# A change to a kernel

A Trainium2 kernel in raw Bass. Each change is traced through the code before it is run; then its result is given, and at the end why.

## The inputs

From the reference program:

~~~python
D_MODEL = 2048
BATCH = 1
SEQ = 512
DEPTH = 1
GRID_W = 64
CTX_LEN = 256
MLA_HEADS = 6
MLA_NOPE = 128
MLA_ROPE = 64
MLA_V = 128
MLA_Q_LORA = 512
MLA_KV_LORA = 256
ML_HEADS = 4
ML_DH = 192
ML_CHUNK = 64
ML_CONV = 3
NA_HEADS = 4
NA_DH = 128
NA_KR = 8
NA_KC = 16
D_FF = 256 * ((8 * D_MODEL // 3 + 255) // 256)
FFN_CONV = 3
ROPE_BASE = 10000.0
EPS = 1e-6
Q_BLOCK = 128
N_MOD = 6
MLA_W = MLA_HEADS * MLA_V
ML_W = ML_HEADS * ML_DH
NA_W = NA_HEADS * NA_DH
D_MIX = MLA_W + ML_W + NA_W
IN_SIZES = (MLA_Q_LORA, MLA_KV_LORA, MLA_ROPE, ML_W, ML_W, ML_W, ML_W, 2 * ML_HEADS, 2 * ML_HEADS, NA_W, NA_W, NA_W)
D_IN = sum(IN_SIZES)
IN_OFFSETS = tuple(sum(IN_SIZES[:i + 1]) for i in range(len(IN_SIZES) - 1))
kernel_name = 'hybrid_mla_mlstm_natten_convffn_dit'
_drawn_inputs = setup_inputs
def setup_inputs(seed: int = 0) -> dict:
    key = jax.random.key(seed)
    ks = jax.random.split(key, 25)
    f32 = jnp.float32
    L = DEPTH
    def nrm(i, shape, scale):
        return jax.random.normal(ks[i], shape, f32) * scale
    return {
        'x': nrm(0, (BATCH, SEQ, D_MODEL), 1.0),
        'c': nrm(1, (BATCH, D_MODEL), 1.0),
        'ctx': nrm(2, (BATCH, CTX_LEN, D_MODEL), 1.0),
        'c_ctx': nrm(3, (D_MODEL,), 1.0),
        'ada_w': nrm(4, (L, D_MODEL, N_MOD * D_MODEL), 0.5 * D_MODEL ** -0.5),
        'ada_b': nrm(5, (L, N_MOD * D_MODEL), 0.02),
        'norm1_g': 1.0 + nrm(6, (L, D_MODEL), 0.02),
        'norm2_g': 1.0 + nrm(7, (L, D_MODEL), 0.02),
        'w_in': nrm(8, (L, D_MODEL, D_IN), D_MODEL ** -0.5),
        'mla_q_norm': 1.0 + nrm(9, (L, MLA_Q_LORA), 0.02),
        'mla_kv_norm': 1.0 + nrm(10, (L, MLA_KV_LORA), 0.02),
        'mla_w_uq': nrm(11, (L, MLA_Q_LORA, MLA_HEADS * (MLA_NOPE + MLA_ROPE)), MLA_Q_LORA ** -0.5),
        'mla_w_uk': nrm(12, (L, MLA_KV_LORA, MLA_HEADS * MLA_NOPE), MLA_KV_LORA ** -0.5),
        'mla_w_uv': nrm(13, (L, MLA_KV_LORA, MLA_HEADS * MLA_V), MLA_KV_LORA ** -0.5),
        'ml_conv_w': nrm(14, (L, ML_CONV, 2 * ML_W), ML_CONV ** -0.5),
        'ml_conv_b': nrm(15, (L, 2 * ML_W), 0.02),
        'ml_i_bias': nrm(16, (L, 2, ML_HEADS), 0.1),
        'ml_f_bias': jnp.linspace(3.0, 6.0, ML_HEADS, dtype=f32) + nrm(17, (L, 2, ML_HEADS), 0.1),
        'na_rpb': nrm(18, (L, NA_HEADS, 2 * NA_KR - 1, 2 * NA_KC - 1), 0.1),
        'w_out': nrm(19, (L, D_MIX, D_MODEL), D_MIX ** -0.5),
        'ffn_w_up': nrm(20, (L, D_MODEL, 2 * D_FF), D_MODEL ** -0.5),
        'ffn_conv_w': nrm(21, (L, FFN_CONV, 2 * D_FF), FFN_CONV ** -0.5),
        'ffn_conv_b': nrm(22, (L, 2 * D_FF), 0.02),
        'ffn_w_down': nrm(23, (L, D_FF, D_MODEL), D_FF ** -0.5),
        'final_norm_g': 1.0 + nrm(24, (D_MODEL,), 0.02),
    }
def setup_inputs(seed=0):
    import zlib
    import numpy as np
    out = dict(_drawn_inputs(seed))
    spreads = {}
    factors = {'ctx': 3.367,
     'ada_b': 2.983,
     'norm1_g': 8.0,
     'norm2_g': 8.0,
     'mla_q_norm': 8.0,
     'mla_kv_norm': 8.0,
     'mla_w_uq': 3.843,
     'mla_w_uk': 4.146,
     'ml_conv_w': 2.955,
     'ml_conv_b': 64.0,
     'ml_i_bias': 28.896,
     'na_rpb': 8.0,
     'ffn_conv_b': 8.0,
     'final_norm_g': 8.212}
    for name, (base, spread) in spreads.items():
        noise = np.random.default_rng([zlib.crc32(name.encode()), seed]).standard_normal(out[name].shape)
        drawn = base * np.exp(spread * noise) if base else spread * noise
        out[name] = __import__('jax').numpy.asarray(drawn.astype(out[name].dtype))
    for name, factor in factors.items():
        out[name] = (out[name] * factor).astype(out[name].dtype)
    return out
~~~

## The kernel

This version passes the check below. Parts that the changes do not touch are left out, as marked.

~~~python
from contextlib import ExitStack
import concourse.bass as bass
from concourse import mybir
F32 = mybir.dt.float32
F32R = mybir.dt.float32r
ACT = mybir.ActivationFunctionType
ALU = mybir.AluOpType
AX_X = mybir.AxisListType.X
P = 128
DM, SEQ, CTX = 2048, 512, 256
TOK = SEQ + CTX
KT = DM // P
GRID_W = 64
ROWS = SEQ // GRID_W
MLA_H, NOPE, ROPE, MLA_V, Q_LORA, KV_LORA = 6, 128, 64, 128, 512, 256
# ... lines 16 to 57 left out
CONVS = [u for u, kind in enumerate(KINDS) if kind == "conv"]
VU = [u for u, kind in enumerate(KINDS) if kind == "value"]
# ... lines 60 to 68 left out
    def at(self, name, shape, offset, dt=F32):
# ... lines 70 to 80 left out
def build_program(nc, A, out):
    outer = ExitStack()
    with outer:
        def sb(name, shape, dt=F32, ctx=outer):
            return ctx.enter_context(nc.sbuf_tensor(name, shape, dt))
        def ps(name, shape, ctx):
            return ctx.enter_context(nc.psum_tensor(name, shape, F32))
        def sem(name):
            return outer.enter_context(nc.semaphore(name))
# ... lines 90 to 98 left out
        gfcol = sb("gfcol", [P, KT])
# ... lines 100 to 120 left out
        ends = stage_front(nc, A, sb, ps, front_sem, sem, proj, vtok, ones, eps, mod, bias_ada, g1col, g2col, gfcol, sc_ffn, lat)
        stage_mix(nc, A, sb, ps, sem, proj, vtok, mix, ones, eps, front, spent, ends, lat, early)
        stage_tail(nc, A, out, ground, ps, sem, ones, eps, mod, sc_ffn, gfcol, early)
def stage_front(nc, A, sb, ps, sem, pool_sem, proj, vtok, ones, eps, mod, bias_ada, g1col, g2col, gfcol, sc_ffn, lat):
# ... lines 125 to 129 left out
    with ExitStack() as ctx:
# ... lines 131 to 153 left out
        ssum, rstd = flat0[:, 0:TOK], flat0[:, TOK:2 * TOK]
# ... lines 155 to 170 left out
        rt = sem("n_root_done")
        rs = sem("n_rstd_done")
# ... lines 173 to 198 left out
        stored = [sem(f"i_stored{s}") for s in range(2)]
# ... lines 200 to 208 left out
        slot_free, done, last = [], [0, 0], [None, None]
        for e in range(NI):
# ... lines 211 to 213 left out
            else:
                done[e % 2] += 1
                last[e % 2] = (stored[e % 2], 16 * done[e % 2])
        ends += [(v_st, 16 * len(VU))] + [(stored[s], 16 * done[s]) for s in range(2)]
        with nc.Block() as block:
# ... lines 219 to 255 left out
            def _(pool):
# ... lines 257 to 261 left out
                pool.dma_start(gfcol[:, :], A["normf"]).then_inc(c_ld, 16)
# ... lines 263 to 283 left out
            def split_hi(act, u, s, i):
# ... lines 285 to 287 left out
                nc.scalar.activation(w_hi[s][:, :, :], raw[s][:, :, :], ACT.Copy).then_inc(hi_ok, 1)
            def store(act, e, slot, row, width):
                act.wait_ge(ev_ok, e + 1)
                act.dma_start(proj[bass.ds(row, P), 0:width], st[slot][:, 0:width]).then_inc(stored[slot], 16)
# ... lines 292 to 295 left out
            def take(act, u):
# ... lines 297 to 299 left out
                if KINDS[u] == "conv":
# ... lines 301 to 303 left out
                    nc.scalar.activation(st[slot][:, 0:w], pt[s][:, 0:w], ACT.Identity, bias=cw[:, c, 3:4],
                                         scale=cw[:, c, 1:2]).then_inc(mid_ok, 1)
                else:
                    nc.scalar.activation(st[slot][:, 0:w], pt[s][:, 0:w], ACT.Sigmoid if KINDS[u] == "gate" else ACT.Copy
                                         ).then_inc(ps_ok[s], 1)
            def give(act, u):
                s, slot, w = u % 2, (u + NF) % 2, width_of(u)
                if u - 1 in VU:
# ... lines 312 to 315 left out
                    nc.scalar.activation(vs[:, :, :].rearrange("p k c -> p (k c)"),
                                         px[:, 2 * (n % 2):2 * (n % 2) + 2, :].rearrange("p a c -> p (a c)")[:, 0:TOK],
                                         ACT.Copy).then_inc(vt_ok, 1)
# ... lines 319 to 327 left out
                act.dma_start(proj[row_at(u):row_at(u) + P, 0:w], st[slot][:, 0:w]).then_inc(stored[slot], 16)
            def first_out(act, e, n):
# ... lines 330 to 333 left out
                if e >= 2:
                    act.wait_ge(stored[e % 2], 16 * (e // 2))
                t = st[e % 2]
                if n < 2:
                    nc.scalar.activation(t[:, :], pt[n][:, 0:TOK], ACT.Copy).then_inc(ev_ok, 1)
                elif n < NFB:
                    nc.scalar.activation(t[:, 0:SEQ], px[:, n - 2, :], ACT.Copy).then_inc(half_ok, 1)
                    nc.scalar.activation(t[:, SEQ:TOK], pt[n - 2][:, TOK:1024], ACT.Copy).then_inc(ev_ok, 1)
                    act.wait_ge(half_ok, n - 1)
                else:
                    nc.scalar.activation(t[:, 0:SEQ], px[:, 2, :], ACT.Copy).then_inc(ev_ok, 1)
                store(act, e, e % 2, (n if n < NFB else NB) * P, TOK if n < NFB else SEQ)
            @block.scalar
            def _(act):
# ... lines 348 to 358 left out
                nc.scalar.activation(rstd[:, 0:SEQ], px[:, 0, :], ACT.Sqrt, bias=eps[:, 0:1],
                                     scale=1.0 / DM).then_inc(rt, 1)
                nc.scalar.activation(rstd[:, SEQ:TOK], px[:, 1, 0:CTX], ACT.Sqrt, bias=eps[:, 0:1],
                                     scale=1.0 / DM).then_inc(rt, 1)
                act.wait_ge(acc_ok, KT)
                for j in range(KT):
# ... lines 365 to 367 left out
                    nc.scalar.activation(st[j % 2][:, 0:2 * P], px[:, 3, 0:2 * P], ACT.Copy).then_inc(row_ok, 1)
# ... lines 369 to 371 left out
                    nc.scalar.activation(wf_hi[:, j % 3, :, :], wf[:, j % 3, :, :], ACT.Copy).then_inc(wfh, 1)
                    act.wait_ge(fl, 2 * (j + 1))
                    nc.scalar.activation(hn_hi[:, j, :], x32(j), ACT.Copy).then_inc(hh, 1)
                split_hi(act, 0, 0, 0)
                act.wait_ge(tr, KT)
                for e, n in enumerate(ORDER):
                    first_out(act, e, n)
                def ada_copy(r):
# ... lines 380 to 382 left out
                    nc.scalar.activation(rows_sb.rearrange("p (a c) -> p a c", a=2), px[:, 0:2, :],
                                         ACT.Copy).then_inc(rows_ok, 1)
                act.wait_ge(pro_mm, KT)
                split_hi(act, 1, 1, 0)
                for u in range(REST):
                    if u == REST - 1:
                        act.wait_ge(mod_ok, 2)
                        act.wait_ge(lat["q_ld"], 16)
                        for k in range(Q_LORA // P):
                            nc.scalar.activation(lat["qg"][:, k, :], lat["ql"][:, k, :], ACT.Copy, scale=lat["gq"][:, k:k + 1]
# ... lines 393 to 407 left out
            def ada_step(dve, k, g):
# ... lines 409 to 413 left out
                if isinstance(k, int) and k == 0:
                    nc.vector.tensor_scalar(acc[g], ada[g % 2], col, None, ALU.mult).then_inc(ada_ok, 1)
                else:
                    nc.vector.scalar_tensor_tensor(acc[g], ada[g % 2], col, acc[g], ALU.mult, ALU.add).then_inc(ada_ok, 1)
            @block.vector
            def _(dve):
# ... lines 420 to 426 left out
                dve.wait_ge(rt, 1)
                nc.vector.reciprocal(rstd[:, 0:SEQ], rstd[:, 0:SEQ]).then_inc(rs, 1)
                dve.wait_ge(rt, 2)
                nc.vector.reciprocal(rstd[:, SEQ:TOK], rstd[:, SEQ:TOK]).then_inc(rs, 1)
                dve.wait_ge(rs, 2)
                def normed(k):
                    nc.vector.tensor_tensor(x32(k), x32(k), rstd, ALU.mult).then_inc(xn, 1)
                normed(0)
                dve.wait_ge(c_ld, 128)
                for j in range(KT):
# ... lines 437 to 443 left out
                    nc.vector.tensor_scalar(scl[:, j, :], mod[:, KT + j, :], 1.0, g1col[:, j:j + 1], ALU.add,
                                            ALU.mult).then_inc(md, 1)
                    dve.wait_ge(md, 3 * j + 3)
                    dve.wait_ge(xn, j + 1)
                    for n, (a, b) in enumerate(((0, SEQ), (SEQ, TOK))):
                        nc.vector.tensor_scalar(x32(j, a, b), x32(j, a, b), scl[:, j, n:n + 1], mod[:, j, n:n + 1],
                                                ALU.mult, ALU.add).then_inc(fl, 1)
# ... lines 451 to 464 left out
                def outer_taps(u):
# ... lines 466 to 471 left out
                    for w in (0, 2):
                        for n, (a, b) in enumerate(spans):
                            to, frm = (slice(a + 1, b), slice(a, b - 1)) if w == 0 else (slice(a, b - 1), slice(a + 1, b))
                            y = st[slot][:, to]
                            ins = nc.vector.scalar_tensor_tensor(y, pt[s][:, frm], cw[:, c, w:w + 1], y, ALU.mult, ALU.add)
# ... lines 477 to 505 left out
                nc.vector.scalar_tensor_tensor(sc_ffn[:, :], mod[:, 4 * KT:5 * KT, 0], 1.0, g2col[:, :], ALU.add,
                                               ALU.mult).then_inc(mod_ok, 1)
# ... lines 508 to 513 left out
            def product(pe, i, s, both):
# ... lines 515 to 520 left out
                for k in range(KT):
                    for n, (w, x) in enumerate(((w_hi, hn_hi), (w_hi, hn_lo), (w_lo, hn_hi))):
# ... lines 523 to 527 left out
            def first_products(pe, k, part):
                pe.wait_ge(hl, k + 1)
                pe.wait_ge(wfl, k + 1)
                if k == 0:
                    pe.wait_ge(rt, 2)
                for e, t in tuple(enumerate(ORDER))[part]:
                    lat = pt[t][:, 0:SEQ] if t < 2 else px[:, t - 2, :]
                    for n, (w, x) in enumerate(((wf_hi, hn_hi), (wf_hi, hn_lo), (wf_lo, hn_hi))):
# ... lines 536 to 677 left out
def stage_mla(nc, A, arena, ps, sem, proj, ones, eps, ident, rqs, rows_st, front, spent, ends, ml, lat):
# ... lines 679 to 709 left out
    rt = sem("a_root_done")
    rs = sem("a_rstd_done")
# ... lines 712 to 733 left out
    with ExitStack() as c2:
# ... lines 735 to 737 left out
        with nc.Block() as block:
# ... lines 739 to 778 left out
            def _(act):
# ... lines 780 to 783 left out
                def read(j):
                    kind, n = JOBS[j]
                    act.wait_ge(up, j + 1)
                    if kind == "qn":
                        nc.scalar.activation(q_n[:, n, :], pj[j % 2][:, 0:SEQ], ACT.Copy).then_inc(ev[j % 2], 1)
                    elif kind == "kn":
                        nc.scalar.activation(k_n[:, n, :], pj[j % 2][:, 0:TOK], ACT.Copy).then_inc(ev[j % 2], 1)
                    else:
                        half = MLA_H * MLA_V // 2
                        nc.scalar.activation(v[:, n, :].rearrange("p (a c) -> p a c", a=2),
                                             pj[j % 2][:, :].rearrange("p (a c) -> p a c", a=2)[:, :, 0:half],
                                             ACT.Copy).then_inc(ev[j % 2], 1)
                for j, (kind, n) in enumerate(JOBS):
                    if j == 2:
                        act.wait_ge(ss_ok, 1)
                        nc.scalar.activation(rqs[:, :], sum_ps[0][:, 0:QT], ACT.Sqrt, bias=eps[:, 0:1],
                                             scale=1.0 / Q_LORA).then_inc(rt, 1)
                        act.wait_ge(ss_ok, 2)
                        nc.scalar.activation(rk[:, :], sum_ps[1][:, 0:TOK], ACT.Sqrt, bias=eps[:, 0:1],
                                             scale=1.0 / KV_LORA).then_inc(rt, 1)
                    if kind != "qr":
                        read(j)
                    if j == 2:
                        act.wait_ge(abs_ok, 1)
                        nc.scalar.activation(E, E, ACT.Exp, scale=-1.0).then_inc(exp_ok, 1)
# ... lines 809 to 811 left out
                    if (kind, n) == ("v", 0):
                        act.wait_ge(r_ld, 160)
                        act.wait_ge(m_ok, 1)
                        nc.scalar.activation(emr[0:4, :], M[0:4, CTX:TOK], ACT.Exp, scale=-1.0).then_inc(em_ok, 1)
                    if (kind, n) == ("v", 1):
                        nc.scalar.activation(emr[32:36, :], M[32:36, CTX:TOK][:, ::-1], ACT.Exp, scale=-1.0).then_inc(em_ok, 1)
            @block.vector
            def _(dve):
# ... lines 820 to 832 left out
                nc.vector.scalar_tensor_tensor(E, GF, -1.0, GF, ALU.mult, ALU.max).then_inc(abs_ok, 1)
                then(nc.vector.tensor_scalar(GI, GI, gb[:, 0:1], None, ALU.add))
                dve.wait_ge(rt, 1)
                nc.vector.reciprocal(rqs[:, :], rqs[:, :]).then_inc(rs, 1)
                dve.wait_ge(rs, 1)
                nc.vector.tensor_scalar(rqs[:, :], rqs[:, :], MLA_SCALE, None, ALU.mult).then_inc(rs, 1)
                dve.wait_ge(rt, 2)
                nc.vector.reciprocal(rk[:, :], rk[:, :]).then_inc(rs, 1)
                dve.wait_ge(rs, 3)
                dve.wait_ge(exp_ok, 1)
                nc.vector.tensor_scalar(U1, E, 1.0, None, ALU.add).then_inc(onep_ok, 1)
                for n in range(KK):
                    nc.vector.scalar_tensor_tensor(kl[:, n, :], kl[:, n, :], gk[:, n:n + 1], rk[:, :], ALU.mult,
                                                   ALU.mult).then_inc(nk_ok, 1)
# ... lines 847 to 849 left out
                then(nc.vector.reciprocal(M, M))
                then(nc.vector.tensor_tensor(L, L, E, ALU.mult))
                then(nc.vector.tensor_tensor(L, L, M, ALU.mult))
                then(nc.vector.scalar_tensor_tensor(E, U1, 0.0, E, ALU.is_equal, ALU.mult))
# ... lines 854 to 856 left out
                for i in range(PAIR):
                    j = MLA_H + i
                    dve.wait_ge(up, j + 1)
                    nc.vector.tensor_tensor(q_r[:, i, :], pj[j % 2][:, 0:SEQ], rope[:, 0, 0:SEQ], ALU.mult).then_inc(rp, 1)
                    nc.vector.tensor_tensor(t1[:, 0:SEQ], pj[j % 2][:, 512:512 + SEQ], rope[:, 1, 0:SEQ],
                                            ALU.mult).then_inc(ev[j % 2], 1)
# ... lines 863 to 866 left out
                nc.vector.tensor_tensor(k_r[:, :], kr[0][:, :], rope[:, 0, :], ALU.mult).then_inc(rp, 1)
                nc.vector.tensor_tensor(t1[:, :], kr[1][:, :], rope[:, 1, :], ALU.mult).then_inc(rp, 1)
# ... lines 869 to 879 left out
                then(nc.vector.tensor_tensor_scan(B, E, LS, 0.0, ALU.mult, ALU.add))
# ... lines 881 to 904 left out
            def _(pe):
                for j, (kind, n) in enumerate(JOBS):
# ... lines 907 to 955 left out
def stage_heads(nc, A, arena, ps, sem, proj, vtok, mix, ident, ones, rqs, rows_st, mla, ml, na, early):
    with ExitStack() as ctx:
        banks = ps("m_banks", [P, 8, SEQ], ctx)
        def bank(a, n=1):
# ... lines 960 to 985 left out
        with nc.Block() as block:
            @block.sync
            def _(sp):
# ... lines 989 to 1023 left out
                sp.wait_ge(one.stored[0], 16 * (MLA_H // 2))
                sp.wait_ge(one.stored[1], 16 * (MLA_H // 2))
# ... lines 1026 to 1028 left out
                sp.wait_ge(two.stored, 16 * ML_H)
# ... lines 1030 to 1089 left out
            def _(act):
                def head_out(h):
                    if h >= 2:
                        act.wait_ge(one.stored[h % 2], 16 * (h // 2))
                    nc.scalar.activation(one.o[h % 2][:, :], bank(6), ACT.Copy).then_inc(one.oe_ok, 1)
                    act.wait_ge(one.oe_ok, h + 1)
                    act.dma_start(mix[h * P:(h + 1) * P, :], one.o[h % 2][:, :]).then_inc(one.stored[h % 2], 16)
# ... lines 1097 to 1100 left out
                for n in range(2):
                    act.wait_ge(one.stored[n], 16 * (MLA_H // 2))
                def head_high(h):
                    if h == 0:
                        act.wait_ge(two.hg_ok, 2 * ML_H)
                    nc.scalar.activation(x_hi[:, LOADED + h, :], bank(2), ACT.Copy).then_inc(three.oe_ok, 1)
                def after(u):
                    if u == 10:
                        act.wait_ge(early["w_ld"], 16)
                        nc.scalar.activation(w_hi[:, :, :], w_raw[:, :, :], ACT.Copy).then_inc(early["hi_ok"], 1)
                    if u >= 11:
                        for k in range(3 * (u - 11), min(3 * (u - 11) + 3, LOADED)):
# ... lines 1113 to 1116 left out
                            nc.scalar.activation(x_hi[:, k, :], x_raw[:, k, :], ACT.Copy).then_inc(early["mh_ok"], 1)
# ... lines 1118 to 1120 left out
def softmax(nc, arena, at, sem, tag, heads, score, v, scale, bias, ident, lag, s_ps, t_ps, o_ps):
# ... lines 1122 to 1126 left out
    pn = [arena.at(f"{tag}_normed{n}", [P, TOK], at + 3072 * n) for n in range(lag)]
# ... lines 1128 to 1130 left out
    mx, nm, rsum, rinv = (arena.at(f"{tag}_{n}", [P, UNITS], at + 96 * i) for i, n in enumerate(("max", "negmax", "sum", "inv")))
# ... lines 1132 to 1149 left out
    f.stored = None if bias else [sem(f"{tag}_stored{n}") for n in range(2)]
    def tensor(pe, drain=None, after=None, ready=None):
# ... lines 1152 to 1162 left out
        for u in range(UNITS + lag):
# ... lines 1164 to 1173 left out
            if u >= lag:
# ... lines 1175 to 1179 left out
                for k in range(KEYT):
                    mm = nc.tensor.transpose(t_ps[:, k * P:(k + 1) * P], pn[w % lag][:, k * P:(k + 1) * P], ident[:, :])
# ... lines 1182 to 1186 left out
    def vector(dve, after=None, head_low=None):
# ... lines 1188 to 1194 left out
        def inverse(u):
            dve.wait_ge(e_ok, u + 1)
            nc.vector.reciprocal(rinv[:, u:u + 1], rsum[:, u:u + 1]).then_inc(r_ok, 1)
# ... lines 1198 to 1200 left out
        for u in range(UNITS + lag):
            if u < UNITS:
                dve.wait_ge(s_ok, u + 1)
                if bias:
                    if u >= 2:
                        dve.wait_ge(e_ok, u - 1)
                    nc.vector.scalar_tensor_tensor(sc[u % 2][:, 0:SEQ], s_ps[u % 2][:, 0:SEQ], scale,
                                                   bias(u // QT, u % QT), ALU.mult, ALU.add).then_inc(mx_ok, 1)
                    nc.vector.tensor_scalar(sc[u % 2][:, SEQ:TOK], s_ps[u % 2][:, SEQ:TOK], scale, None,
                                            ALU.mult).then_inc(b_ok, 1)
# ... lines 1211 to 1214 left out
                else:
                    nc.vector.tensor_reduce(mx[:, u:u + 1], s_ps[u % 2][:, 0:TOK], AX_X, ALU.max).then_inc(mx_ok, 1)
                    dve.wait_ge(mx_ok, u + 1)
                    nc.vector.tensor_scalar(nm[:, u:u + 1], mx[:, u:u + 1], scale(u % QT), -1.0, ALU.mult,
                                            ALU.mult).then_inc(nm_ok, 1)
# ... lines 1220 to 1232 left out
    def gpsimd(pool, after=None):
        for u in range(UNITS):
# ... lines 1235 to 1237 left out
            nc.gpsimd.tensor_scalar(pn[u % lag][:, :], pr[u % lag][:, :], rinv[:, u:u + 1], None, ALU.mult).then_inc(n_ok, 1)
            if after:
                after(u)
    def scalar(act, head_out, drain=None, after=None):
        def turned(w):
# ... lines 1243 to 1246 left out
            nc.scalar.activation(pT[h % 2][:, 0:4, t * P:(t + 1) * P],
                                 t_ps[:, 0:4 * P].rearrange("p (k q) -> p k q", q=P), ACT.Copy).then_inc(ta_ok, 1)
# ... lines 1249 to 1257 left out
        for u in range(UNITS + lag):
            if lag == 3 and u >= lag:
                turn_and_out(u)
            if u < UNITS:
# ... lines 1262 to 1264 left out
                src, k = (sc[u % 2][:, :], 1.0) if bias else (s_ps[u % 2][:, 0:TOK], scale(u % QT))
                nc.scalar.activation(pr[u % lag][:, :], src, ACT.Exp, bias=nm[:, u:u + 1], scale=k,
# ... lines 1267 to 1276 left out
def mlstm(nc, arena, sem, ml, bank, ident, ones):
# ... lines 1278 to 1314 left out
    stored = f.stored = sem("g_stored")
# ... lines 1316 to 1319 left out
        at = 0
# ... lines 1321 to 1328 left out
    def put(sp, h, mix):
        sp.wait_ge(hg_ok, 2 * (h + 1))
        r = MLA_H * MLA_V + h * ML_D
        sp.dma_start(mix[r:r + ML_D, :].rearrange("(a p) t -> p a t", p=HALF), ho[:, :, :]).then_inc(stored, 16)
    def added(pool, h):
        if h >= 1:
            pool.wait_ge(stored, 16 * h)
# ... lines 1336 to 1338 left out
    def gated(pool, h):
        for n in range(2):
            pool.wait_ge(ha_ok, 2 * h + n + 1)
            nc.gpsimd.tensor_tensor(ho[:, n, :], ho[:, n, :], og[:, 2 * h + n, :], ALU.mult).then_inc(hg_ok, 1)
# ... lines 1343 to 1372 left out
        at = 0
# ... lines 1374 to 1378 left out
    def scalar(act):
        def read_sums(h):
# ... lines 1381 to 1383 left out
            for d in range(2):
                for n in range(2):
                    nc.scalar.activation(num[:, 2 * d + n, :], o_ps[d][n], ACT.Copy).then_inc(oe_ok, 1)
# ... lines 1387 to 1392 left out
    def floors(dve, h):
# ... lines 1394 to 1396 left out
        for d in range(2):
# ... lines 1398 to 1400 left out
            nc.vector.scalar_tensor_tensor(dinv[DEN, d, :], num[DEN, 2 * d, :], -1.0, emb[DEN, ML_H * d + h, :],
                                           ALU.mult, ALU.max).then_inc(d_ok, 1)
# ... lines 1403 to 1405 left out
    def invert(dve, h, d):
        dve.wait_ge(d_ok, 4 * h + 3 + d)
        nc.vector.reciprocal(dinv[DEN, d, :], dinv[DEN, d, :]).then_inc(i_ok, 1)
    def invert_columns(dve):
        dve.wait_ge(cd_ok, 1)
        nc.vector.reciprocal(rcol[:, :], b_ps[:, 0:2 * QT]).then_inc(ci_ok, 1)
        dve.wait_ge(ci_ok, 1)
        for d in range(2):
            for t in range(QT):
                n = QT * d + t
                ins = nc.vector.tensor_scalar(dinv[:, d, t * P:(t + 1) * P], ident[:, :], rcol[:, n:n + 1], None, ALU.mult)
            ins.then_inc(i_ok, 1)
    def scaled(dve, h, d):
        dve.wait_ge(bc_ok, 2 * h + d + 1)
        dve.wait_ge(oe_ok, 4 * (h + 1))
        for n in range(2):
            a = num[0:HALF, 2 * d + n, :]
            nc.vector.tensor_tensor(a, a, b_ps[0:HALF, :], ALU.mult).then_inc(h_ok, 1)
    def vector(dve):
        def products(n):
# ... lines 1426 to 1428 left out
            if st >= QT:
                both = ring[s][:, :].rearrange("p (d t) -> p d t", d=2)
                nc.vector.scalar_tensor_tensor(both, s_ps[n % 3].unsqueeze(1).to_broadcast([P, 2, SEQ]), ML_SCALE,
                                               both, ALU.mult, ALU.mult).then_inc(a_ok, 1)
                return
            w1, w0 = lat_widths(st)
            for dst, frm in ((slice(0, w1), slice(0, w1)), (slice(w1, w1 + w0), slice(st * P, SEQ))):
                nc.vector.scalar_tensor_tensor(ring[s][:, dst], s_ps[n % 3][:, frm], ML_SCALE, ring[s][:, dst], ALU.mult,
                                               ALU.mult).then_inc(a_ok, 1)
        for n in range(UNITS):
            products(n)
            h, i = n // KEYT - 1, n % KEYT
            if h >= 0:
                if i == 0:
                    floors(dve, h)
                elif i < 3:
                    invert(dve, h, i - 1)
                elif i < 5:
                    scaled(dve, h, i - 3)
    def finish(dve, u):
# ... lines 1449 to 1453 left out
        elif u < 4:
            scaled(dve, h, u - 2)
# ... lines 1456 to 1514 left out
def stage_tail(nc, A, out, ground, ps, sem, ones, eps, mod, sc_ffn, gfcol, early):
# ... lines 1516 to 1521 left out
    with ExitStack() as ctx:
# ... lines 1523 to 1537 left out
        t4 = [ground.at(f"f_t4_{n}", [P, w, SEQ // 2], at) for n, (w, at) in enumerate(((2, 11776), (2, 208512), (4, 138880)))]
# ... lines 1539 to 1544 left out
        u_hi, u_lo, u_raw = ([[ground.at(f"f_u_{n}{b}_{j}", [P, SEQ], at + skip, kind) for j, at in enumerate(u_at[b])] for b in range(2)]
# ... lines 1546 to 1548 left out
        rstd = ssum[:, :]
# ... lines 1550 to 1553 left out
        pn = [ps(f"f_pn{n}", [P, SEQ], ctx) for n in range(2)]
# ... lines 1555 to 1560 left out
        rt = sem("f_root_done")
        rs = sem("f_rstd_done")
# ... lines 1563 to 1565 left out
        w_ld = [early["w_ld"], sem("f_w_loaded1")]
        hi_ok, lo_ok = early["hi_ok"], early["lo_ok"]
        mm_ok = sem("f_mm_done")
        mid_ok = sem("f_conv_middle")
        left_ok = sem("f_conv_left")
        ev_ok = sem("f_psum_read")
        gate_ok = sem("f_gate_silu")
        u_ok = sem("f_u_full")
# ... lines 1574 to 1579 stand in the diff
        th_ok = sem("f_form_hi_done")
        tl_ok = sem("f_form_lo_done")
        sd_ok = sem("f_shift_step_done")
        sl = [sem(f"f_block_loaded{n}") for n in range(2)]
        bs_ok = sem("f_block_summed")
        bh_ok = sem("f_block_hi_done")
        bl_ok = sem("f_block_lo_done")
        pq_ok = sem("f_part_done")
# ... lines 1588 to 1596 left out
        stored = sem("f_stored")
        F0 = KT
        HALF_T = SEQ // 2
        EARLY, LATE = slice(0, HALF_T), slice(HALF_T, SEQ)
        SUM_AT = 4
        def item(n):
            k, at = n % KT, EARLY if n < KT else LATE
            return k, at, h[:, k, at]
        bank = [[pt[0], pt[1], pb[0]], [pb[1], pf[0], pf[1]]]
# ... lines 1606 to 1626 left out
        def form(q, k):
            if q == 0:
                return x_hi[:, k, EARLY], x_lo[:, k, EARLY]
            if q in (1, 2):
                return t_hi[q - 1][:, k, :], t_lo[q - 1][:, k, :]
            if q == 3:
                return x_hi[:, HK + k, EARLY], x_lo[:, HK + k, EARLY]
            if q == 4:
                return t3[:, k, LATE], t3[:, k, EARLY]
            if q == 5:
                return x_hi[:, HK + k, LATE], x_lo[:, HK + k, LATE]
            return x_hi[:, k, LATE], x_lo[:, k, LATE]
# ... lines 1639 to 1646 left out
        with nc.Block() as block:
# ... lines 1648 to 1652 left out
            def _(sp):
# ... lines 1654 to 1707 left out
                sp.dma_start(h[:, 0:4, :], hd[:, 0:4, :]).then_inc(h_ld[0], 16)
                load_down(0, 2, 0)
                sp.wait_ge(u_first[2], 16 * (GT - 8))
                sp.dma_start(h[:, 4:KT, :], hd[:, 4:KT, :]).then_inc(h_ld[1], 16)
                put_u(last + PLAIN, 1)
                load_down(0, 3, 1)
                for g in range(GROUPS):
                    with sp.Fori(2 if g == 0 else 0, KT // 2) as m:
# ... lines 1716 to 1725 stand in the diff
                    pool.wait_ge(ev_ok, m + 1)
                    pool.dma_start(hd[:, m, :], h[:, m, :]).then_inc(h_st[max(0, m - KT + 3)], 16)
                def get_u(g, a, b, signal):
                    for j in range(a, b):
                        pool.dma_start(u_raw[g % 2][j][:, :], ud[GT * g + j, :, :]).then_inc(signal, 16)
                def kept(tiles):
                    for n in range(2):
                        pool.wait_ge(u_st[n], 16 * ((tiles + 1 - n) // 2))
# ... lines 1734 to 1738 left out
                get_u(0, 4, 8, u_first[1])
                pool.wait_ge(pq_ok, 7 * last + 6)
                get_u(0, 8, GT, u_first[2])
                kept(2 * GT)
                pool.wait_ge(pq_ok, 7 * PAIRS)
                get_u(1, 0, GT, u_ld[1])
                for g in range(2, GROUPS):
# ... lines 1746 to 1751 stand in the diff
                    act.wait_ge(mm_ok, t - 1)
                nc.scalar.activation(w_hi[s][:, 0:kt, :], raw[s][:, 0:kt, :], ACT.Copy).then_inc(hi_ok, 1)
            def square(act, t, n, m, s):
                act.wait_ge(ev_ok, t + 1)
                if positive(n - 1):
                    act.wait_ge(acc, n)
                nc.scalar.activation(sq[s], h[:, bass.ds(m, 1), :].rearrange("p a t -> p (a t)"),
# ... lines 1759 to 1763 left out
            def root(act, n, at):
                act.wait_ge(ss_ok, n)
                nc.scalar.activation(rstd[:, at], pn[(n - 1) % 2][:, 0:HALF_T], ACT.Sqrt, bias=eps[:, 0:1],
                                     scale=1.0 / DM).then_inc(rt, 1)
            def block_high(act, i, q, par, r):
# ... lines 1769 to 1778 left out
                nc.scalar.activation(slot_of(w_hi, q), source(par, q), ACT.Copy).then_inc(bh_ok, 1)
            def part_copy(act, i, q, par):
                act.wait_ge(pq_ok, 7 * i + q + 1)
                to, at, frm, turn = {0: (0, EARLY, 0, 1), 1: (1, LATE, 2, 2), 2: (0, LATE, 0, 1), 6: (1, EARLY, 0, 2)}[q]
                if positive(i) and q < 6:
                    act.wait_ge(cv_ok, 2 * (i - 1) + turn)
                nc.scalar.activation(c[to][:, at], bank[par][frm][:, 0:HALF_T], ACT.Copy).then_inc(ra_ok, 1)
            def block_middle(act, i, s):
# ... lines 1787 to 1794 left out
                nc.scalar.activation(y[s][:, :], c[s][:, :], ACT.Identity, bias=conv[:, col, 3:4].rearrange("p a b -> p (a b)"),
                                     scale=conv[:, col, 1:2].rearrange("p a b -> p (a b)")).then_inc(mid_ok, 1)
            def gate(act, done):
                act.wait_ge(*done)
                nc.scalar.activation(y[0][:, :], y[0][:, :], ACT.Silu).then_inc(gate_ok, 1)
            def u_high(act, g, j):
# ... lines 1801 to 1804 left out
                nc.scalar.activation(u_hi[g % 2][j][:, :], u_raw[g % 2][j][:, :], ACT.Copy).then_inc(uh_ok, 1)
            def form_high(act, q, k):
                if q == 1:
                    act.wait_ge(ts_ok, k + 1)
                    to, frm, shift = t_hi[0][:, k, :], h[:, k, LATE], None
                elif q == 2:
                    act.wait_ge(ts_ok, summed_by(2, k))
                    to, frm, shift = t_hi[1][:, k, :], h[:, HK + k, LATE], mod[:, 3 * KT + HK + k, 0:1]
                elif q == 4:
                    act.wait_ge(ts_ok, summed_by(4, k))
                    act.wait_ge(tl_ok, k + 1)
                    to, frm, shift = t3[:, k, LATE], h[:, k, EARLY], shd[:, k:k + 1]
                else:
                    act.wait_ge(ts_ok, summed_by(6, k))
                    to, frm, shift = x_hi[:, k, LATE], fourth(k), None
                if shift is None:
                    nc.scalar.activation(to, frm, ACT.Copy).then_inc(th_ok, 1)
# ... lines 1822 to 1827 left out
            def middle(act, n, s):
# ... lines 1829 to 1832 left out
                nc.scalar.activation(y[s][:, :], (pt if n else pf)[s][:, :], ACT.Identity, bias=conv[:, 2 * n + s, 3:4],
                                     scale=conv[:, 2 * n + s, 1:2]).then_inc(mid_ok, 1)
            @block.scalar
            def _(act):
                def out_pair(i):
                    split_hi(act, 2 * i + 1, 1, i, KT)
                    square(act, 2 * i, 2 * i, 2 * i, 0)
                    split_hi(act, 2 * i + 2, 0, i + 1, KT)
                    square(act, 2 * i + 1, 2 * i + 1, 2 * i + 1, 1)
                out_pair(0)
# ... lines 1843 to 1855 stand in the diff
                square_half(act, KT - 2, LATE, (ev_ok, KT - 1), KT - 2)
                for n in range(2, 8):
                    high(act, n)
                square_half(act, KT - 1, LATE, (ev_ok, KT), KT - 1)
                for n in range(8, 12):
                    high(act, n)
                root(act, 2, LATE)
                for n in range(12, KT):
# ... lines 1864 to 1866 left out
                nc.scalar.activation(w_hi[0][:, :, :], raw[0][:, :, :], ACT.Copy).then_inc(hi_ok, 1)
                act.wait_ge(mm_ok, F0)
                for n in range(KT, 2 * KT):
                    high(act, n)
                    if n == KT + HK:
                        act.wait_ge(w_ld[1], 16 * (KT // 2 + 2))
                        nc.scalar.activation(w_hi[1][:, :, :], raw[1][:, :, :], ACT.Copy).then_inc(hi_ok, 1)
# ... lines 1874 to 1919 left out
                def closing(i, par, r):
# ... lines 1921 to 1924 left out
                    else:
                        act.wait_ge(w_ld[0], 16 * (D0 // 2 + 1))
                        act.wait_ge(bl_ok, 7 * PAIRS)
                        nc.scalar.activation(down_hi[:, :, :], raw[0][:, 0:GT, :], ACT.Copy).then_inc(hi_ok, 1)
# ... lines 1929 to 1962 left out
                    else:
                        for m in range(KT // 2):
                            down_pair(m)
                            if m >= 1:
                                for j in range(2 * m - 2, min(2 * m, GT)):
                                    u_high(act, g + 1, j)
                split_hi(act, t + KT - 1, 1, i + KT // 2 - 1, GT)
                nc.scalar.activation(warm[:, :], eps[:, :], ACT.Sqrt)
# ... lines 1971 to 1979 stand in the diff
                    dve.wait_ge(mm_ok, t - 1)
                nc.vector.tensor_tensor(w_lo[s][:, 0:kt, :], raw[s][:, 0:kt, :], w_hi[s][:, 0:kt, :].bitcast(F32),
                                        ALU.subtract).then_inc(lo_ok, 1)
            def split_lo_into(dve, t, to, frm, high):
                dve.wait_ge(hi_ok, t)
                nc.vector.tensor_tensor(to[:, :, :], frm[:, :, :], high[:, :, :].bitcast(F32), ALU.subtract).then_inc(lo_ok, 1)
            def outer(dve, n, s):
# ... lines 1987 to 1989 left out
                nc.vector.scalar_tensor_tensor(y[s][:, 1:SEQ], src[:, 0:SEQ - 1], conv[:, 2 * n + s, 0:1], y[s][:, 1:SEQ],
                                               ALU.mult, ALU.add).then_inc(left_ok, 1)
                dve.wait_ge(left_ok, 2 * n + s + 1)
                nc.vector.scalar_tensor_tensor(y[s][:, 0:SEQ - 1], src[:, 1:SEQ], conv[:, 2 * n + s, 2:3], y[s][:, 0:SEQ - 1],
                                               ALU.mult, ALU.add).then_inc(ev_ok, 1)
            def block_outer(dve, i, s):
# ... lines 1996 to 1998 left out
                nc.vector.scalar_tensor_tensor(y[s][:, 1:SEQ], c[s][:, 0:SEQ - 1], conv[:, col, 0:1].rearrange(
                    "p a b -> p (a b)"), y[s][:, 1:SEQ], ALU.mult, ALU.add).then_inc(cl_ok, 1)
                dve.wait_ge(cl_ok, 2 * i + s + 1)
                nc.vector.scalar_tensor_tensor(y[s][:, 0:SEQ - 1], c[s][:, 1:SEQ], conv[:, col, 2:3].rearrange(
                    "p a b -> p (a b)"), y[s][:, 0:SEQ - 1], ALU.mult, ALU.add).then_inc(cv_ok, 1)
            def times(dve, n, par, stores, done):
                dve.wait_ge(gate_ok, n + 1)
                dve.wait_ge(*done)
                if positive(stores):
                    dve.wait_ge(u_st[par], 16 * stores)
                nc.vector.tensor_tensor(u_full[par][:, :], y[0][:, :], y[1][:, :], ALU.mult).then_inc(u_ok, 1)
# ... lines 2010 to 2013 left out
            def form_sum(dve, q, k):
                base, late, early, upper = h[:, k, LATE], h[:, HK + k, LATE], h[:, k, EARLY], h[:, HK + k, EARLY]
# ... lines 2016 to 2049 left out
            def part_add(dve, i, q, par):
                to, at, frm, copied = {3: (0, EARLY, 1, 1), 4: (1, LATE, 0, 2), 5: (0, LATE, 2, 3)}[q]
                dve.wait_ge(pq_ok, 7 * i + q + 1)
                dve.wait_ge(ra_ok, 4 * i + copied)
                nc.vector.tensor_tensor(c[to][:, at], bank[par][frm][:, 0:HALF_T], c[to][:, at], ALU.add).then_inc(rd_ok, 1)
            def form_low(dve, q, k):
                dve.wait_ge(th_ok, HK * {1: 0, 2: 1, 4: 2, 6: 3}[q] + k + 1)
                to, frm, high, shift = {
                    1: (t_lo[0][:, k, :], h[:, k, LATE], t_hi[0][:, k, :], None),
                    2: (t_lo[1][:, k, :], h[:, HK + k, LATE], t_hi[1][:, k, :], mod[:, 3 * KT + HK + k, 0:1]),
                    4: (t3[:, k, EARLY], h[:, k, EARLY], t3[:, k, LATE], shd[:, k:k + 1]),
                    6: (x_lo[:, k, LATE], fourth(k), x_hi[:, k, LATE], None)}[q]
                if shift is None:
# ... lines 2063 to 2065 left out
            def add(dve, t, m, s, group):
                dve.wait_ge(mm_ok, t + 1)
                ht = h[:, bass.ds(m, 1), :].rearrange("p a t -> p (a t)")
                nc.vector.scalar_tensor_tensor(ht, pt[s][:, :], mod[:, bass.ds(group * KT + m, 1), 0:1].rearrange(
                    "p a b -> p (a b)"), ht, ALU.mult, ALU.add).then_inc(ev_ok, 1)
# ... lines 2071 to 2074 left out
            def add_half(dve, m, at, done, group, read):
                dve.wait_ge(*done)
                src = (pt if at is EARLY else pb)[m % 2]
                nc.vector.scalar_tensor_tensor(h[:, m, at], src[:, 0:HALF_T], mod[:, group * KT + m, 0:1], h[:, m, at],
                                               ALU.mult, ALU.add).then_inc(read, 1)
# ... lines 2080 to 2083 left out
            def invert(dve, n, at):
                dve.wait_ge(rt, n)
                nc.vector.reciprocal(rstd[:, at], rstd[:, at]).then_inc(rs, 1)
                dve.wait_ge(rs, n)
            @block.vector
            def _(dve):
# ... lines 2090 to 2106 left out
                out_pair(1)
                dve.wait_ge(x_ld[1], 16)
                with dve.Fori(2, KT // 2 - 1) as i:
                    out_pair(i)
                def first_low(s):
                    dve.wait_ge(hi_ok, F0 + 1 + s)
                    nc.vector.tensor_tensor(first_lo[s][:, :, :], raw[s][:, :, :], first_hi[s][:, :, :].bitcast(F32),
                                            ALU.subtract).then_inc(lo_ok, 1)
# ... lines 2115 to 2125 stand in the diff
                        dve.wait_ge(h_st[max(0, n - KT + 3)], 16 if n else 16 * (KT - 2))
                    nc.vector.scalar_tensor_tensor(f, h[:, k, at], sc_ffn[:, k:k + 1], rstd[:, at],
                                                   ALU.mult, ALU.mult).then_inc(xn, 1)
                def low(n):
                    k, at, f = item(n)
                    dve.wait_ge(hh, n + 1)
                    nc.vector.scalar_tensor_tensor(x_lo[:, k, at], f, mod[:, 3 * KT + k, 0:1],
                                                   x_hi[:, k, at].bitcast(F32), ALU.add, ALU.subtract).then_inc(hl, 1)
                for n in range(2 * KT):
                    if n == 2:
                        add_half(dve, KT - 2, LATE, (mm_ok, KT - 1), 2, ev_ok)
                    if n == 4:
                        add_square_half(dve, KT - 2, LATE, KT + 1, KT + 1)
                    if n == 8:
                        add_half(dve, KT - 1, LATE, (mm_ok, KT), 2, ev_ok)
                    if n == 10:
                        add_square_half(dve, KT - 1, LATE, KT + 2, KT + 2)
                    if n == 14:
                        invert(dve, 2, LATE)
# ... lines 2145 to 2241 left out
                for g in range(GROUPS):
# ... lines 2243 to 2263 left out
                    else:
                        for m in range(KT // 2):
                            if g == 0 and m == 2:
                                dve.wait_ge(h_ld[1], 16)
                            down(m)
                            if m >= 1:
                                for j in range(2 * m - 2, min(2 * m, GT)):
# ... lines 2271 to 2277 stand in the diff
                add_square_half(dve, KT - 2, EARLY, 2 * KT + 1, 2 * KT + 2)
                add_half(dve, KT - 1, EARLY, (half_ok, 4), 5, read_ok)
                add_square_half(dve, KT - 1, EARLY, 2 * KT + 2, 2 * KT + 3)
                invert(dve, 3, EARLY)
                for n in range(2 * KT):
                    if n == 1:
                        add_half(dve, KT - 2, LATE, (mm_ok, t + KT - 1), 5, ev_ok)
                    if n == 3:
                        add_square_half(dve, KT - 2, LATE, 2 * KT + 3, 2 * KT + 4)
                    if n == 9:
                        add_half(dve, KT - 1, LATE, (mm_ok, t + KT), 5, ev_ok)
                    if n == 11:
# ... lines 2290 to 2296 stand in the diff
                    pe.wait_ge(*free)
                elif positive(t - 1):
                    pe.wait_ge(ev_ok, t - 1)
                a, b = tiles or (w_hi[s], w_lo[s])
                for k in ks:
                    if first and k < LOADED:
                        pe.wait_ge(ml_ok, k + 1)
                    if loaded and k in loaded:
                        pe.wait_ge(*loaded[k])
                    for n, (m, v) in enumerate(((a, v_hi), (a, v_lo), (b, v_hi))):
# ... lines 2307 to 2309 left out
            def product_low_last(pe, t, ks, v_hi, v_lo, free):
# ... lines 2311 to 2313 left out
                for k in ks:
                    for n, v in enumerate((v_hi, v_lo)):
# ... lines 2316 to 2320 left out
            def half_products(pe, t, ks, v_hi, v_lo, sums):
                def one(s, at, to, done, mid=None):
                    for k in ks:
                        if mid and k == SUM_AT:
                            mid()
                        for n, (w, v) in enumerate(((w_hi, v_hi), (w_hi, v_lo), (w_lo, v_hi))):
                            mm = nc.tensor.matmul(to[s][:, 0:HALF_T], w[s][:, k, :], v(k, at), start=(k == 0 and n == 0),
                                                  stop=(k == len(ks) - 1 and n == 2))
                    mm.then_inc(done, 1)
                for s in range(2):
                    pe.wait_ge(lo_ok, t + s + 1)
                    pe.wait_ge(ev_ok, t + s - 1)
                    one(s, EARLY, pt, half_ok)
                one(0, LATE, pb, mm_ok, sums)
                one(1, LATE, pb, mm_ok)
            def part(pe, i, q, par):
# ... lines 2337 to 2354 left out
                for k in range(HK):
                    high, low = form(q, k)
                    for n, (w, v) in enumerate(((a, high), (a, low), (b, high))):
                        mm = nc.tensor.matmul(to[:, 0:HALF_T], w[:, k, :], v, start=(q in (0, 1, 3) and k == 0 and n == 0),
                                              stop=(k == HK - 1 and n == 2), skip_group_check=True)
                mm.then_inc(pq_ok, 1)
            def sum_half(pe, n, at, summed):
                pe.wait_ge(acc, summed)
                nc.tensor.matmul(pn[(n - 1) % 2][:, 0:HALF_T], ones[:, :], ssum[:, at], start=True, stop=True).then_inc(ss_ok, 1)
            def first_pair(pe):
                for n in range(2 * KT):
                    k, at, _ = item(n)
                    if n == SUM_AT:
                        sum_half(pe, 2, LATE, KT + 3)
                    pe.wait_ge(hl, n + 1)
                    for s in range(2):
                        if n == 0:
                            pe.wait_ge(lo_ok, F0 + 1 + s)
                        for m, (w, v) in enumerate(((first_hi, x_hi), (first_hi, x_lo), (first_lo, x_hi))):
# ... lines 2374 to 2378 left out
            def _(pe):
# ... lines 2380 to 2389 left out
                half_products(pe, KT - 2, every, in_hi, in_lo, lambda: sum_half(pe, 1, EARLY, KT + 1))
# ... lines 2391 to 2420 left out
                half_products(pe, t + KT - 2, ks, hidden_hi, hidden_lo, lambda: sum_half(pe, 3, EARLY, 2 * KT + 4))
                sum_half(pe, 4, LATE, 2 * KT + 6)
def layouts(x, c, ctx, c_ctx, ada_w, ada_b, norm1_g, norm2_g, w_in, mla_q_norm, mla_kv_norm,
# ... lines 2424 to 2430 left out
    def at(col):
        if col is None:
# ... lines 2433 to 2494 left out
~~~

## The check

Each version is built for the chip and then run in the instruction-level simulator with its race detector on. The run must end, and the outputs must be finite and agree with the reference within bounds. A version can fail by a data race, a semaphore race, a deadlock, NaN or inf, wrong values, a read of memory that it has not written, or a refusal by the build. The simulator fills memory that was never written with NaN and refuses most reads of bytes that still belong to an earlier tile. The race detector takes semaphore waits and drains, with what follows from them, as order. Queue order serves between TensorE's matmuls and transposes, except in the row-tile case below; on another engine it does not order a compute instruction's write after an earlier compute instruction's read, whatever the distance. It also counts as data races, when nothing orders them, two engines on one PSUM bank and 32-partition quadrant, reads included; two matmuls from different row tiles of one tiling mode into one bank and quadrant; and two Pool instructions in which different Q7 cores both read or both write the same 16 partitions, the cores being counted from each operand's start partition. A wait on an engine's compute instruction covers its earlier compute instructions. Most reads of SBUF or PSUM bytes last written under another tensor's name are refused, padding included.

## Change 1, to the kernel above

~~~diff
--- before.py
+++ after.py
@@ -1574,6 +1574,10 @@
         uh_ok = sem("f_u_hi_done")
         ul_ok = sem("f_u_lo_done")
         fin = sem("f_final")
+        fp_ok = sem("f_final_gpsimd")
+        gs_ok = sem("f_gain_taken")
+        rc_ok = sem("f_rstd_copied")
+        BY_POOL = range(9, 14)
         h_st = [sem(f"f_h_stored{n}") for n in range(3)]
         u_first = [sem(f"f_u_first_loaded{n}") for n in range(3)]
         ts_ok = sem("f_form_summed")
@@ -1716,10 +1720,12 @@
                         for s in range(2):
                             load_down(g, 2 * m + s, s)
                 rows = out.rearrange("(k p) t -> p k t", p=P)
-                for a, b, at in ((0, 8, EARLY), (8, 16, EARLY), (0, 4, LATE), (4, 8, LATE), (8, 12, LATE), (12, 16, LATE)):
-                    sp.wait_ge(fin, b if at is EARLY else KT + b)
+                for a, b, at, done, count in ((0, 8, EARLY, fin, 8), (8, 16, EARLY, fin, KT), (0, 5, LATE, fin, KT + 5),
+                                              (9, 12, LATE, fp_ok, 3), (5, 9, LATE, fin, KT + 9), (12, 14, LATE, fp_ok, 5),
+                                              (14, 16, LATE, fin, KT + 11)):
+                    sp.wait_ge(done, count)
                     sp.dma_start(rows[:, a:b, at], h[:, a:b, at]).then_inc(stored, 16)
-                sp.wait_ge(stored, 96)
+                sp.wait_ge(stored, 112)
             @block.gpsimd
             def _(pool):
                 for m in range(KT):
@@ -1746,6 +1752,10 @@
                     kept((g + 1) * GT)
                     pool.wait_ge(mm_ok, D0 + KT * (g - 1))
                     get_u(g, 0, GT, u_ld[g % 2])
+                pool.wait_ge(rs, 4)
+                for n, k in enumerate(BY_POOL):
+                    pool.wait_ge(gs_ok, n + 1)
+                    nc.gpsimd.tensor_tensor(h[:, k, LATE], h[:, k, LATE], rstd[:, LATE], ALU.mult).then_inc(fp_ok, 1)
             def split_hi(act, t, s, i, kt):
                 act.wait_ge(w_ld[s], 16 * (i + 1))
                 if positive(t - 1):
@@ -1843,13 +1853,15 @@
                 with act.Fori(1, KT // 2 - 1) as i:
                     out_pair(i)
                 split_hi(act, KT - 1, 1, KT // 2 - 1, KT)
-                for s in range(2):
+                def first_high(s):
                     act.wait_ge(w_ld[s], 16 * (KT // 2 + 1))
                     nc.scalar.activation(first_hi[s][:, :, :], raw[s][:, :, :], ACT.Copy).then_inc(hi_ok, 1)
+                first_high(0)
                 nc.scalar.activation(warm[:, :], eps[:, :], ACT.Sqrt)
                 square_half(act, KT - 2, EARLY, (read_ok, 1), KT - 2)
                 square_half(act, KT - 1, EARLY, (read_ok, 2), KT - 1)
                 root(act, 1, EARLY)
+                first_high(1)
                 act.wait_ge(half_ok, 2)
                 high(act, 0)
                 high(act, 1)
@@ -1971,9 +1983,13 @@
                 square_half(act, KT - 2, EARLY, (read_ok, 3), 2 * KT + 1)
                 square_half(act, KT - 1, EARLY, (read_ok, 4), 2 * KT + 2)
                 root(act, 3, EARLY)
+                for k in BY_POOL:
+                    nc.scalar.activation(h[:, k, LATE], h[:, k, LATE], ACT.Copy, scale=gfcol[:, k:k + 1]).then_inc(gs_ok, 1)
                 square_half(act, KT - 2, LATE, (ev_ok, t + KT - 1), 2 * KT + 1)
                 square_half(act, KT - 1, LATE, (ev_ok, t + KT), 2 * KT + 2)
                 root(act, 4, LATE)
+                act.wait_ge(rs, 4)
+                nc.scalar.activation(pn[0][:, 0:HALF_T], rstd[:, LATE], ACT.Copy).then_inc(rc_ok, 1)
             def split_lo(dve, t, s, kt):
                 dve.wait_ge(hi_ok, t + 1)
                 if positive(t - 1):
@@ -2115,11 +2131,11 @@
                 split_lo(dve, KT - 1, 1, KT)
                 first_low(0)
                 add_half(dve, KT - 2, EARLY, (half_ok, 1), 2, read_ok)
-                first_low(1)
                 add_square_half(dve, KT - 2, EARLY, KT - 1, KT - 1)
                 add_half(dve, KT - 1, EARLY, (half_ok, 2), 2, read_ok)
                 add_square_half(dve, KT - 1, EARLY, KT, KT)
                 invert(dve, 1, EARLY)
+                first_low(1)
                 def normed(n):
                     k, at, f = item(n)
                     if n in (0, KT - 2, KT - 1):
@@ -2271,7 +2287,8 @@
                                     u_low(dve, g + 1, j)
                 def scaled(n):
                     k, at = item(n)[0:2]
-                    nc.vector.scalar_tensor_tensor(h[:, k, at], h[:, k, at], gfcol[:, k:k + 1], rstd[:, at],
+                    nc.vector.scalar_tensor_tensor(h[:, k, at], h[:, k, at], gfcol[:, k:k + 1],
+                                                   pn[0][:, 0:HALF_T] if n > KT else rstd[:, at],
                                                    ALU.mult, ALU.mult).then_inc(fin, 1)
                 split_lo(dve, t + KT - 1, 1, GT)
                 add_half(dve, KT - 2, EARLY, (half_ok, 3), 5, read_ok)
@@ -2290,7 +2307,10 @@
                         add_square_half(dve, KT - 1, LATE, 2 * KT + 4, 2 * KT + 5)
                     if n == KT:
                         invert(dve, 4, LATE)
-                    scaled(n)
+                    if n == KT + 1:
+                        dve.wait_ge(rc_ok, 1)
+                    if n - KT not in BY_POOL:
+                        scaled(n)
             def product(pe, t, s, ks, v_hi, v_lo, first=False, free=None, tiles=None, loaded=None):
                 pe.wait_ge(lo_ok, t + 1)
                 if free:
~~~

### Trace

1. The diff, in order.
 - Three semaphores (`fp_ok`, `gs_ok`, `rc_ok`) and `BY_POOL = range(9, 14)`.
 - SP: six output DMAs become seven, with waits on `fin` or `fp_ok`; the final count is 112.
 - Pool: `rs` wait, then five in-place multiplies of `h[:, k, LATE]` by `rstd[:, LATE]`.
 - ACT, front: the s=1 high half moves behind `root(act, 1, EARLY)`.
 - ACT, end: five gain copies in place on `h[:, k, LATE]`; a copy of `rstd[:, LATE]` into `pn[0]`, counted by `rc_ok`.
 - DVE, front: `first_low(1)` moves behind `invert(dve, 1, EARLY)`.
 - DVE, end: `scaled` reads `pn[0]` for n > KT, skips k 9 to 13 of LATE, and waits on `rc_ok` at n = 17.

2. SP counts. The DVE loop issues `scaled` for n = 0..15, so `fin` reaches 8 and 16. LATE gives k = 0..8, so `fin` = 21 after k = 4 and 25 after k = 8; then k = 14 and 15 give 27. The table asks for KT+5 = 21 for rows 0:5, KT+9 = 25 for 5:9, KT+11 = 27 for 14:16. Pool's k = 9, 10, 11 give `fp_ok` 3 for rows 9:12, and k = 12, 13 give 5 for 12:14. All 16 late tiles leave exactly once. Seven DMAs add 7 × 16 = 112, the final wait, and that full total needs every DMA complete.

3. Front move, deadlock question: does `root(act, 1)` need the s=1 first weight? `root` waits on `ss_ok` 1, raised by PE's `sum_half(pe, 1, EARLY, KT + 1)` inside `half_products(pe, KT - 2, ...)`. That function waits on `lo_ok` t+s+1 = 15 and 16, the ordinary splits, and on `ev_ok` t+s-1. `acc` 17 comes from the two EARLY `add_square_half` calls, now without `first_low(1)` ahead of them. DVE's `invert(dve, 1)` waits on `rt` 1 from that root. Then `first_high(1)` raises `hi_ok` to F0+2 and `first_low(1)` waits for F0+2. PE's `first_pair` waits for `lo_ok` F0+1 before its first matmuls of s=0 and for F0+2 before those of s=1. The order of increments on both semaphores is unchanged. The load of `raw[1]` depends on an earlier release; its SP lines are left out, but a release by `lo_ok` F0+2 would merely come later. No cycle appears.

4. Front move, lost ordering: did `first_low(1)`'s wait protect anything between its old and new places? `first_low(0)` already waits on F0+1, which covers every ACT instruction through `first_high(0)`, including the last `split_hi`. The old F0+2 wait added only the second copy itself. The halves added in between have their own waits (`half_ok`, square and `acc` counts). The lifetimes of `first_hi[1]` and `first_lo[1]` begin later, which narrows them. This closes.

5. ACT gain copies: `activation(h[:, k, LATE], h[:, k, LATE], ACT.Copy, scale=gfcol[:, k:k + 1])`. A Copy with a pointer scale already appears for `lat["qg"]`, and the operands are fp32 SBUF. Who last touched k = 9..13? DVE's `add` wrote them, and ACT's squares read them. An ACT write after an earlier ACT read needs a wait, since queue order does not serve. `root(act, 3)` waits on `ss_ok` 3, whose matmul waits on `acc` 2·KT+4 = 36. The EARLY half calls carry previous counts 2·KT+2 and 2·KT+3, so 36 is the addition of the KT-1 EARLY square. All additions of earlier squares precede it on DVE, and each needs its square done. A wait on that DVE instruction covers the `add` writes too. The reads and writes of tiles 9 to 13 are therefore complete.

6. `gfcol` on ACT: the writer is Pool's DMA with `c_ld` in the front stage, before DVE's wait for 128 there. Later ACT waits on many DVE increments, which carries that order. The same name is read, and nothing rewrites it in printed lines.

7. Pool: it waits on `rs` 4, then `gs_ok` 1..5. `rs` is one per `invert`, four in all, so 4 is the LATE reciprocal of the final norm. Each tile k = 9+n is behind its own gain copy. Both inputs and the output are in SBUF at partition 0, so each Q7 core keeps its own 16 partitions, which the Trainium skill's GPSIMD page gives as the mapping. The tiles are distinct, so no Pool instruction rereads another's result. Pool reaches this block after its last `get_u`, whose waits concern earlier groups and the stores of the `u` tiles. No PSUM operand is used.

8. `rstd` after that: ACT, Pool and DVE at n = KT all read `rstd[:, LATE]` after `rs` 4, and these reads of SBUF by different engines are harmless together. Does anyone write it again? The last `invert` is the fourth, and `ssum` additions end before `sum_half` 4.

9. The PSUM copy: `pn[0][:, 0:HALF_T]` is 256 fp32, 1 KiB of its own bank. Past users: `sum_half` 3 writes `pn[0]`, root 3 reads it; `sum_half` 4 and root 4 use `pn[1]`. Could ACT's write race its own root 3 read? It waits on `rs` 4, DVE's `invert(4)` waits on `rt` 4, and `rt` 4 covers the earlier root 3. PE's write is covered by `ss_ok` 3. After the copy, DVE waits on `rc_ok` 1 at n = 17 before its first read; n = 16 uses `rstd`. Neither PE nor ACT touches that bank afterwards. The PSUM page of the Trainium skill permits a 4-byte ScalarE write and warns against two engines in one bank and quadrant; `rc_ok` separates them.

10. DVE operand legality: `scalar_tensor_tensor` takes `h` and the `[P,1]` scalar from SBUF and one tensor from PSUM, within the limit of one PSUM tensor input. Values: h·g·rstd by DVE, and (h·g)·rstd on ACT then Pool, equal up to fp32 rounding.

11. End deadlock: ACT's gain copies add no wait and precede the LATE squares. DVE's adds at n = 1 and 9 do not need them. `invert(4)` at n = 16 needs root 4, which needs `ss_ok` 4, which needs the LATE squares. ACT then waits on `rs` 4, already owed by DVE, and DVE waits on `rc_ok` only after `invert`. The chain is straight. DVE's writes to h 14 and 15 LATE follow the squares through root 4.

12. Weighing: no fault was found. The riskiest new access is ACT's in-place write of `h[:, 9..13, LATE]` after its own squares, closed by `act.wait_ge(ss_ok, n)` in `root(act, 3, EARLY)` through `acc` 36. What remains are unprinted lines: SP's reload waits and the total number of semaphores. The forecast is a pass.

Verdict before the run: it passes the check (chance of passing: 88 in 100).

### Result

The version passed the check.

## Why change 1 passed

A near version failed with a data race:

~~~text
PsumBankConflict: PSUM bank conflict (core 0): Activation READ(f_pn0) and the earlier DVE READ(f_pn0) both use PSUM bank 6, partitions 0-31, and nothing orders them: the earlier instruction is DVE instruction #1830 and engine Activation is only synchronized with DVE instructions through #1819.
[cut]
~~~

From that version to this one:

~~~diff
--- before.py
+++ after.py
@@ -1753,5 +1753,5 @@
                     pool.wait_ge(mm_ok, D0 + KT * (g - 1))
                     get_u(g, 0, GT, u_ld[g % 2])
-                pool.wait_ge(rc_ok, 1)
+                pool.wait_ge(rs, 4)
                 for n, k in enumerate(BY_POOL):
                     pool.wait_ge(gs_ok, n + 1)
@@ -1990,5 +1990,5 @@
                 root(act, 4, LATE)
                 act.wait_ge(rs, 4)
-                nc.scalar.activation(rstd[:, LATE], pn[0][:, 0:HALF_T], ACT.Copy).then_inc(rc_ok, 1)
+                nc.scalar.activation(pn[0][:, 0:HALF_T], rstd[:, LATE], ACT.Copy).then_inc(rc_ok, 1)
             def split_lo(dve, t, s, kt):
                 dve.wait_ge(hi_ok, t + 1)
@@ -2289,5 +2289,5 @@
                     k, at = item(n)[0:2]
                     nc.vector.scalar_tensor_tensor(h[:, k, at], h[:, k, at], gfcol[:, k:k + 1],
-                                                   pn[0][:, 0:HALF_T] if at is LATE else rstd[:, at],
+                                                   pn[0][:, 0:HALF_T] if n > KT else rstd[:, at],
                                                    ALU.mult, ALU.mult).then_inc(fin, 1)
                 split_lo(dve, t + KT - 1, 1, GT)
@@ -2307,7 +2307,7 @@
                         add_square_half(dve, KT - 1, LATE, 2 * KT + 4, 2 * KT + 5)
                     if n == KT:
-                        dve.wait_ge(rt, 4)
-                        nc.vector.reciprocal(pn[0][:, 0:HALF_T], rstd[:, LATE]).then_inc(rs, 1)
-                        dve.wait_ge(rs, 4)
+                        invert(dve, 4, LATE)
+                    if n == KT + 1:
+                        dve.wait_ge(rc_ok, 1)
                     if n - KT not in BY_POOL:
                         scaled(n)
~~~

The change could most easily have broken at the copy of `rstd[:, LATE]` through `pn[0]`, because ACT and DVE both work near one PSUM bank. ACT's copy waits only for `rs` 4. DVE has passed that point too and goes straight on to `scaled(KT)`.

In this version `scaled(KT)` takes `rstd[:, at]` from SBUF, chosen by `if n > KT`. DVE's first read of `pn[0]` comes after `dve.wait_ge(rc_ok, 1)`, so ACT's write to the bank is complete.

The near version had DVE write the reciprocal into `pn[0]`. It then let every LATE `scaled` read `pn[0]`, while ACT read the same tile into `rstd`. `act.wait_ge(rs, 4)` ordered ACT after the reciprocal, but not after or before `scaled(KT)`, and DVE had no wait on `rc_ok`. The message reports `READ(f_pn0)` on both engines in bank 6, with ACT synchronized only through #1819 while #1830 is the other read. DVE issues eleven LATE `scaled` after the reciprocal, all reading `pn[0]`. If #1819 is the reciprocal, #1830 is one of the last of them, and none of the eleven is ordered against ACT's read.

The deciding rule is that two engines on one bank and quadrant need an order, reads included. The message shows it, and the Trainium skill's PSUM page measures ScalarE and VectorE reads colliding in the same way, with mostly wrong data for the readers. The near version on a chip: not run.

The trace in hindsight. The forecast was right. Step 9 decided it: "`n = 16` uses `rstd`", and `rc_ok` 1 precedes the first DVE read of `pn[0]`. The recount agrees: `fin` 21, 25 and 27, `fp_ok` 3 and 5, seven DMAs for 112, `acc` 17 and 36, and 256 fp32 as 1 KiB.

Step 12 ranked the in-place write of `h` as riskiest, but the near version broke at the bank of step 9. Step 3 rested on left-out SP reload lines. Step 6 took the `gfcol` load to be covered by `c_ld` 128, whose other increments are not printed. The pass settles both in the simulator, and the open doubt about the number of semaphores.

To carry over. When a value is copied between SBUF and PSUM by one engine while another engine uses that bank, check that a semaphore orders every access of the two, read against read as well, from the producer's signal to the first use after the copy.
